# A change to a kernel

A Trainium2 kernel in raw Bass for eight cores. Each change is traced through the code before it is run; then its result is given, and at the end why.

## The inputs

From the reference program:

~~~python
D_MODEL = 1024
BATCH = 4
SEQ = 4096
DEPTH = 1
CHUNK = 64
N_META = 16
Q_BLOCK = 128
D_CONV = 512
CONV_WIDTH = 31
N_HEADS = 8
QK_NOPE = 64
QK_ROPE = 32
V_HEAD = 64
D_ATTN = N_HEADS * V_HEAD
Q_LORA = 384
KV_LORA = 256
ROPE_THETA = 10000.0
D_MIX = D_CONV + D_ATTN
D_IN = 2 * D_CONV + Q_LORA + KV_LORA + QK_ROPE
D_FF = 2816
FFN_CONV_WIDTH = 3
EPS = 1e-6
NEG = -1e30
def setup_inputs(seed: int = 0) -> dict:
    key = jax.random.key(seed)
    ks = jax.random.split(key, 24)
    f32 = jnp.float32
    def nrm(k, shape, scale):
        return jax.random.normal(k, shape, f32) * scale
    def gain(k, shape):
        return 1.0 + 0.02 * jax.random.normal(k, shape, f32)
    L = DEPTH
    return {
        'x': jax.random.normal(ks[0], (BATCH, SEQ, D_MODEL), f32),
        'meta_tokens': nrm(ks[1], (N_META, D_MODEL), 1.0),
        'mix_norm_g': gain(ks[2], (L, D_MODEL)),
        'w_in': nrm(ks[3], (L, D_MODEL, D_IN), D_MODEL ** -0.5),
        'q_norm_g': gain(ks[4], (L, Q_LORA)),
        'w_uq': nrm(ks[5], (L, Q_LORA, N_HEADS * (QK_NOPE + QK_ROPE)), Q_LORA ** -0.5),
        'kv_norm_g': gain(ks[6], (L, KV_LORA)),
        'w_ukv': nrm(ks[7], (L, KV_LORA, N_HEADS * (QK_NOPE + V_HEAD)), KV_LORA ** -0.5),
        'conv_w': nrm(ks[8], (L, CONV_WIDTH, D_CONV), CONV_WIDTH ** -0.5),
        'conv_b': nrm(ks[9], (L, D_CONV), 0.02),
        'conv_ln_g': gain(ks[10], (L, D_CONV)),
        'conv_ln_b': nrm(ks[11], (L, D_CONV), 0.02),
        'conv_out_g': gain(ks[12], (L, D_CONV)),
        'attn_out_g': gain(ks[13], (L, D_ATTN)),
        'w_out': nrm(ks[14], (L, D_MIX, D_MODEL), D_MIX ** -0.5),
        'ffn_norm_g': gain(ks[15], (L, D_MODEL)),
        'w_ffn_up': nrm(ks[16], (L, D_MODEL, 2 * D_FF), D_MODEL ** -0.5),
        'ffn_conv_w': nrm(ks[17], (L, FFN_CONV_WIDTH, 2 * D_FF), FFN_CONV_WIDTH ** -0.5),
        'ffn_conv_b': nrm(ks[18], (L, 2 * D_FF), 0.02),
        'w_ffn_down': nrm(ks[19], (L, D_FF, D_MODEL), D_FF ** -0.5),
        'final_norm_g': gain(ks[20], (D_MODEL,)),
    }
~~~

## The kernel

This version passes the check below. Parts that the changes do not touch are left out, as marked.

~~~python
import numpy as np
import ml_dtypes
from contextlib import ExitStack
import concourse.bass as bass
import concourse.mybir as mybir
from concourse.bass_utils import run_bass_kernel_spmd
F32 = mybir.dt.float32
BF = mybir.dt.bfloat16
AF = mybir.ActivationFunctionType
ALU = mybir.AluOpType
D = 1024
SEG = 512
SEGW = SEG + 2
NQ = 4 * SEGW
HALO = 32
NOWN = 2048
NPRE = 2048
NMETA = 16
NK = NPRE + NMETA + NOWN
KOWN = NPRE + NMETA
EPS = 1e-6
SCALE = 96 ** -0.5
NEGM = -30000.0
V_GOUT = 0
V_CB = 8
V_LG = V_CB + 16
V_LB = V_LG + 16
V_FW = V_LB + 16
V_FB = V_FW + 132
NV = V_FB + 44
class Arena:
    def __init__(self, nc, lo=16512, hi=229344):
        self.nc = nc
        self.lo = lo
        self.hi = hi
        self.n = 0
    def _size(self, shape, dt):
        n = 1
        for x in shape[1:]:
            n *= x
        b = n * (2 if dt == BF else 4)
        return (b + 31) // 32 * 32
    def up(self, name, shape, dt=F32):
        sz = self._size(shape, dt)
        off = self.lo
        self.lo += sz
        assert self.lo <= self.hi, ("SBUF overflow", name, self.lo, self.hi)
        self.n += 1
        return self.nc.alloc_sbuf_tensor_at("%s_%d" % (name, self.n), list(shape), dt, offset=off)
    def down(self, name, shape, dt=F32):
        sz = self._size(shape, dt)
        self.hi -= sz
        assert self.lo <= self.hi, ("SBUF overflow", name, self.lo, self.hi)
        self.n += 1
        return self.nc.alloc_sbuf_tensor_at("%s_%d" % (name, self.n), list(shape), dt, offset=self.hi)
def blocks_of(n, bs=128):
    return [(r, min(bs, n - r)) for r in range(0, n, bs)]
def build():
    nc = bass.Bass("TRN2", target_bir_lowering=False)
    es = ExitStack()
    def dram(name, shape, dt=F32, out=False):
        return nc.dram_tensor(name, list(shape), dt, kind="ExternalOutput" if out else "ExternalInput")
# ... lines 63 to 88 left out
    h1_d = nc.dram_tensor("h1_spill", [NOWN, D], F32, kind="Internal")
    A = Arena(nc)
# ... lines 91 to 94 left out
    phase_mean = cpat[:, 36:164]
    vecs = A.up("vecs", [128, NV])
# ... lines 97 to 108 left out
    ps = es.enter_context(nc.psum_tensor("ps", [128, 8, 512], F32))
# ... lines 110 to 120 left out
    R = A.up("R", [128, 16, 4, 136], BF)
    mark_R = A.lo
    T = A.up("T", [128, 16, 36, 32], BF)
# ... lines 124 to 131 left out
    uTh = A.up("uTh", [128, 4, 128], BF)
# ... lines 133 to 141 left out
    A.lo = mark_swT
    uT = A.up("uT", [128, 4, 4, 4, 128], BF)
    A.lo = mark_wuq
    xts += [A.up("xt%d" % (3 + i), [128, D]) for i in range(2)]
    NX = len(xts)
    A.lo = mark_R
# ... lines 148 to 159 left out
    wstage = [A.up("wst%d" % i, [128, 512]) for i in range(2)]
    A.lo, A.hi = mark1, top_hi
    y1 = A.up("y1", [128, 16, 128])
    ybf = A.up("ybf", [128, 16, 132], BF)
    ysq = A.up("ysq", [128, 16, 132], BF)
    cstat = A.up("cstat", [128, 3, 132])
    A.lo = mark1 + 24288
    y0 = A.up("y0", [128, 16, 132])
    y2 = A.up("y2", [128, 16, 128])
    ys = [y0, y1, y2, y0]
    A.lo = mark1 + 24288
    swsq = A.up("swsq", [128, 16, 132], BF)
    A.lo = mark_persist
    A.hi = top_hi
# ... lines 174 to 179 left out
    A.lo = top_hi - 4 * 4096
    gffn = A.up("gffn", [128, D])
    xt5 = [A.up("xt5_%d" % i, [128, D]) for i in range(3)]
    A.lo = mark_act + 4 * 4096
# ... lines 184 to 188 left out
    A.lo = mark_swT
    accs = [[A.up("acc%d_%d" % (i, z), [128, SEG]) for z in range(2)] for i in range(3)]
    sgs = [A.up("sg%d" % i, [128, SEG]) for i in range(2)]
    A.lo = nT2_lo = mark_persist + 4096
# ... lines 193 to 197 left out
    def sem(name):
        return es.enter_context(nc.semaphore(name))
# ... lines 200 to 222 left out
    def units_of(b):
        return [n for n in (kv_at.get(b), q_at.get(b)) if n is not None]
# ... lines 225 to 227 left out
    GL = []
# ... lines 229 to 232 left out
    def on_dve(b):
        return b < 17 and b % 2 == 1
    def n_dve(b):
        return sum(on_dve(x) for x in range(b))
    def n_act(b):
        return b - n_dve(b)
# ... lines 239 to 253 left out
    s_relh = sem("halo_phases_placed")
# ... lines 255 to 273 left out
    s_glu = sem("glu_done")
    END1 = [(s_nT, n_act(NB1)), (s_nTb, n_dve(NB1)), (s_latT, NU1), (s_lat, NU1), (s_glu, 20), (s_pltr, NU1), (s_pglu, 20), (s_nb, NB1)]
    CU = [(s, v) for s in range(3) for v in range(4)] + [(3, -1)] + [(3, v) for v in range(4)]
    STAT_AFTER = {5: 0, 9: 1, 13: 2}
    NORM_AFTER = {7: 0, 11: 1, 14: 2}
    s_pcv = sem("conv_product")
    s_y = sem("conv_biased")
    s_ybf = sem("conv_bf16")
    s_ysq = sem("conv_squared")
    s_pstat = sem("ln_sums")
    s_mean = sem("ln_mean_copied")
    s_m2a = sem("ln_mean_squared")
    s_var = sem("ln_var_steps")
    s_sq2 = sem("ln_root")
    s_rs = sem("ln_rstd")
    s_t1 = sem("ln_centred")
    s_t2 = sem("ln_scaled")
    s_hz = sem("ln_halo_steps")
# ... lines 292 to 295 left out
    s_rsT = sem("swish_rstd_placed")
    def last_conv_unit(s):
        return max(x for x, cu in enumerate(CU) if cu[0] == s)
    def tok_cols(tile, halo, kc, k, r):
        return halo[:, kc, :] if k < 0 else tile[:, kc, k * SEG + r:k * SEG + r + 128]
    s_ropeq = sem("ropeq_loaded")
    s_wst = [sem("wout_staged%d" % i) for i in range(2)]
    s_wout = sem("wout_scaled")
    s_msk = sem("mask_rows_loaded")
# ... lines 305 to 307 left out
    v_cols = [kb * 128 for kb in range(16)] + [NPRE] + [KOWN + kb * 128 for kb in range(16)]
    def key_unit(pr, c0, eng):
        return ("K", pr, c0, NMETA if c0 == NPRE else SEG, eng)
    def value_unit(pr, i):
        return ("V", pr, v_sets[i], NMETA if i == 4 else 128, "dve")
    def query_unit(h, k):
        return ("Q", h, k, 8 if k < 0 else SEG, "dve")
    def attention_units(h):
        us = []
        hb = [(kb * 128, 128, kb) for kb in range(16)] + [(NPRE, NMETA, 16)] + [(KOWN + kb * 128, 128, 17 + kb) for kb in range(12)]
        for k in range(4):
            banks = []
            for j in range(k):
                banks += [[(j * 512 + r, 128, 96, j * 4 + r // 128, 0)] for r in range(0, 512, 128)]
                banks += [[(KOWN + j * 512 + r, 128, 96, 17 + j * 4 + r // 128, 0)] for r in range(0, 512, 128)]
            banks += [[(k * 512 + r, 128, 97, k * 4 + r // 128, 0)] for r in range(0, 512, 128)]
            dia = [(KOWN + k * 512 + 128 * d, 128, 105, 17 + k * 4 + d, 128 * d) for d in range(4)]
            banks += [[dia[0]], [dia[1], dia[3]], [(NPRE, NMETA, 96, 16, 0)], [dia[2]]]
            ng = len(banks) // 2
            for gi in range(ng):
                grp = []
                for bk in range(2):
                    c0 = 0
                    for (kc0, nk, K, bi, qo) in banks[2 * gi + bk]:
                        grp.append((kc0, nk, K, bi, qo, bk * 512 + c0))
                        c0 += SEG - qo
                us.append(("G", h, k, grp, gi == 0, gi == ng - 1))
            us.append(("E", h, k))
        us.append(("H", h, -1, hb, True, True))
        us.append(("E", h, -1))
        return us
    def evictions(un):
        return 1 if un[0] in ("V", "S") or (un[0] == "Q" and un[2] < 0) else 2 if un[0] == "K" else 3
    def spread(us, extra):
        out, done, g, spent = [], 0, 0, 0
        ng = sum(x[0] == "G" for x in us)
        total = sum(evictions(x) for x in extra)
        for x in us:
            out.append(x)
            if x[0] == "G":
                g += 1
                while done < len(extra) and spent * ng < total * g:
                    out.append(extra[done])
                    spent += evictions(extra[done])
                    done += 1
        return out + extra[done:]
    def slot_units(h, k):
        return [x for x in attention_units(h) if x[2] == k]
    def slot_supply(pr, h, k, eng):
        return [key_unit(pr, k * SEG, eng), query_unit(h, k), key_unit(pr, KOWN + k * SEG, eng), value_unit(pr, k), value_unit(pr, 5 + k)]
    U3 = slot_supply(0, 0, 0, "act") + [key_unit(0, NPRE, "act"), value_unit(0, 4)]
    for k in range(3):
        U3 += spread(slot_units(0, k), slot_supply(0, 0, k + 1, "act"))
    U3 += spread(slot_units(0, 3), [query_unit(0, -1)] + [query_unit(1, k) for k in (0, 1, 2, 3, -1)])
    U3 += slot_units(0, -1)
    for h in range(1, 8):
# ... lines 364 to 371 left out
        mixed = []
        for i in range(max(len(supply), len(more))):
            mixed += supply[i:i + 1] + more[2 * i:2 * i + 2]
        mixed += more[2 * max(len(supply), len(more)):]
        if h == 1:
            mixed = [y for i, x in enumerate(mixed) for y in ([("S", i // 4 - 1, None, None, "dve"), x] if i in (4, 8, 12, 16) else [x])]
        U3 += spread(attention_units(h), mixed)
    gidx, eidx, slot, nprod_at = {}, {}, {}, {}
    slot_user = []
# ... lines 381 to 409 left out
    NG, NE = len(gidx), len(eidx)
    bank7_before = {u: bank7[i - 1] for i, u in enumerate(bank7) if i >= 1}
    def needed(un):
        _, h, k, grp, first, last = un
        tiles = {(m[0] // SEG * SEG if m[0] < NPRE else NPRE if m[0] == NPRE else KOWN + (m[0] - KOWN) // SEG * SEG) for m in grp}
        us = [supply_of[("K", h // 2, c0)] for c0 in tiles] + [supply_of[("Q", h, k)]]
        return (max([act_at[x] for x in us if x in act_at], default=0), max([kv_at3[x] for x in us if x in kv_at3], default=0),
                max(q_at3[x] for x in us if x in q_at3))
    def needed_values(un):
        return max(kv_at3[supply_of[("V", un[1] // 2, m[2] if un[0] == "H" else m[3])]] for m in un[3])
# ... lines 420 to 434 left out
    NSP = [5, 6, 5]
    NPROD = len(nprod_at)
    DOWN_BANK = [4, 0, 2, 6]
    def up_bank(m):
        return 2 * ((m + 1) % 3)
    UPU = [(j, k) for j in range(22) for k in range(4)]
# ... lines 441 to 476 left out
    def sp_program(e):
# ... lines 478 to 480 left out
        for b, (src, row, nb, r0, g, kcol, wcol, ck, cq) in enumerate(B1):
# ... lines 482 to 488 left out
            if b == 3:
                e.dma_start(cpat[:], cpat_d.ap()).then_inc(s_cpat, 16)
                e.dma_start(vecs[:], vecs_d.ap()).then_inc(s_vecs, 16)
            if b == 5:
                e.dma_start(gq[:], gq_d.ap()).then_inc(s_gq, 16)
            if b == 29:
                e.wait_ge(s_glu, 4)
                for f in range(4):
                    for gm in range(4):
                        for i in range(4):
                            e.dma_start(R[f * 32:f * 32 + 32, 4 * i + gm, :, 0:8],
                                        uTh[gm * 32:gm * 32 + 32, i, f * 32:f * 32 + 32].rearrange("c (s n) -> c s n", s=4)).then_inc(s_relh, 16)
        for s in range(4):
            e.wait_ge(s_glu, 8 + 4 * s)
            for f in range(4):
                for gm in range(4):
                    e.dma_start(R[f * 32:f * 32 + 32, gm:16:4, s, 8:136], uT[gm * 32:gm * 32 + 32, :, s, f, :]).then_inc(s_rel[s], 16)
        for (s, v) in END1:
            e.wait_ge(s, v)
        for i in range(4):
            e.dma_start(KTs[i][64:96, :], krotT[:, :]).then_inc(s_msk, 16)
            e.dma_start(KTs[i][96:113, :], maskk_d.ap()).then_inc(s_msk, 16)
            e.dma_start(QTs[i][96:113, :, :].rearrange("p k c -> p (k c)"), maskq_d.ap()).then_inc(s_msk, 16)
# ... lines 512 to 522 left out
        for c in range(2):
            for g in range(16):
                e.dma_start(swH[g % 4 * 32:g % 4 * 32 + 32, g // 4, c:8:2], swHp[64 + 32 * c:96 + 32 * c, g, :], allow_slow_non_contiguous=True).then_inc(s_swT, 16)
        e.wait_ge(s_swr, 1)
        for f in range(4):
            for r in range(4):
                e.dma_start(statc[f * 32:f * 32 + 32, 2, 1 + r:17:4], rs_out[r * 32:r * 32 + 32, f:16:4], allow_slow_non_contiguous=True).then_inc(s_rsT, 16)
        for c in range(2):
            e.dma_start(statc[c:8:2, 2, 0:1], rs_out[0:4, 16 + c:17 + c]).then_inc(s_rsT, 16)
        for n in range(16):
            if n >= 2:
                e.wait_ge(s_wout, n - 1)
            kc, hf = n // 2, n % 2
            e.dma_start(wstage[n % 2][:], wout_d.ap()[:, kc, hf * 512:(hf + 1) * 512]).then_inc(s_wst[n % 2], 16)
        e.wait_ge(s_prod, NPROD)
        e.dma_start(gfin[:], gfin_d.ap()).then_inc(s_gains5, 16)
# ... lines 539 to 572 left out
    def pool_program(e):
# ... lines 574 to 577 left out
        for t in range(STEPS1):
            b = t - 6
            if 0 <= b < NB1:
                nb = B1[b][2]
                for n in units_of(b):
                    e.wait_ge(s_usq, n + 1)
                    e.tensor_scalar(statu[:nb, 3 * n + 1:3 * n + 2], statu[:nb, 3 * n:3 * n + 1], EPS, None, ALU.add).then_inc(s_ume, 1)
                    e.wait_ge(s_ume, n + 1)
                    e.tensor_tensor(statu[:nb, 3 * n + 2:3 * n + 3], statu[:nb, 3 * n + 1:3 * n + 2], mhalf[:nb, 0:1], ALU.pow).then_inc(s_urc, 1)
            b = t - 1
            if 0 <= b < NB1:
                nb = B1[b][2]
                e.wait_ge(s_xsq, b + 1)
                e.tensor_scalar(stat1[:nb, 3 * b + 1:3 * b + 2], stat1[:nb, 3 * b:3 * b + 1], EPS, None, ALU.add).then_inc(s_xme, 1)
                e.wait_ge(s_xme, b + 1)
                e.tensor_tensor(stat1[:nb, 3 * b + 2:3 * b + 3], stat1[:nb, 3 * b + 1:3 * b + 2], mhalf[:nb, 0:1], ALU.pow).then_inc(s_xrc, 1)
# ... lines 594 to 603 left out
        for (s, v) in END1:
            e.wait_ge(s, v)
        for x, (s, v) in enumerate(CU):
            if s >= 1 and x != 13:
                e.wait_ge(s_pstat, s)
            e.wait_ge(s_y, x + 1)
            if v < 0:
                e.tensor_copy(ybf[:, :, 128:132], ys[s][:, :, 128:132]).then_inc(s_ybf, 1)
            else:
                e.tensor_copy(ybf[:, 4 * v:4 * v + 4, 0:128], ys[s][:, 4 * v:4 * v + 4, 0:128]).then_inc(s_ybf, 1)
        e.wait_ge(s_pcv, 17)
        for i in range(2):
            e.memset(Vts[i][:, :, :, 64:65], 1.0).then_inc(s_mem3, 1)
        nw = 0
        for u in sorted(list(q_at3) + [s_at[s] - 10.5 for s in s_at] + [s_at[3] + 2.5]):
            if u == s_at[3] + 2.5:
                e.wait_ge(s_kvd, kv_at3[s_at[3]])
                e.tensor_tensor(rs_out[:, 0:16], rs_in[:, 0:16], mhalf[:, 0:1].broadcast_to([128, 16]), ALU.pow)
                e.tensor_tensor(rs_out[0:4, 16:18], rs_in[0:4, 16:18], mhalf[0:4, 0:1].broadcast_to([4, 2]), ALU.pow).then_inc(s_swr, 1)
                e.wait_ge(s_swr, 1)
                continue
# ... lines 625 to 639 left out
            QT = QTs[h % 4]
# ... lines 641 to 760 left out
                    mm = e.transpose(psb[:, b % 2, kc * 128:kc * 128 + nb], nbs[b % 2][:nb, kc * 128:(kc + 1) * 128], ident[:nb, :nb])
                mm.then_inc(s_ptr, 1)
    def pe_stats(e, s):
        w = 132 if s == 3 else 128
        e.wait_ge(s_ybf, last_conv_unit(s) + 1)
        e.wait_ge(s_ysq, last_conv_unit(s) + 1)
        if s >= 1:
            e.wait_ge(s_m2a, s)
            e.wait_ge(s_var, 2 * s)
        for g in range(16):
            e.matmul(ps[:, 5, 0:w], phase_mean, ybf[:, g, 0:w], start=(g == 0), stop=(g == 15), skip_group_check=True)
        for g in range(16):
            mm = e.matmul(ps[:, 5, 256:256 + w], phase_mean, ysq[:, g, 0:w], start=False, stop=(g == 15), skip_group_check=True)
        mm.then_inc(s_pstat, 1)
    def pe_stage2(e):
        e.wait_ge(s_nT, n_act(NB1))
        e.wait_ge(s_nTb, n_dve(NB1))
        e.wait_ge(s_latT, NU1)
        e.wait_ge(s_lat, NU1)
        e.wait_ge(s_relh, 16 * 64)
        for x, (s, v) in enumerate(CU):
            if v == 0:
                e.wait_ge(s_rel[s], 16 * 16)
            if s == 0:
                e.wait_ge(s_T, 4 * v + 4)
            if x >= 5:
                e.wait_ge(s_y, x - 4)
            if v < 0:
                for g in range(16):
                    for m in range(1, 9):
                        mm = e.matmul(ps[:, x % 5, g * 4:g * 4 + 4], T[:, g, 4 * m:4 * m + 4, :].rearrange("p a b -> p (a b)"), R[:, g, :, m - 1],
                                      start=(g == 0 and m == 1), stop=(m == 8), skip_group_check=True)
            else:
                for gi in range(4):
                    g = 4 * v + gi
                    for m in range(9):
                        mm = e.matmul(ps[:, x % 5, gi * 128:gi * 128 + 128], T[:, g, 4 * m:4 * m + 4, :].rearrange("p a b -> p (a b)"), R[:, g, s, m:m + 128],
                                      start=(gi == 0 and m == 0), stop=(m == 8), skip_group_check=True)
            mm.then_inc(s_pcv, 1)
            if x in STAT_AFTER:
                if x == 5:
                    e.wait_ge(s_cpat, 16)
                    e.wait_ge(s_plat, NU1)
                pe_stats(e, STAT_AFTER[x])
    def pe_attention(e):
        e.wait_ge(s_w3, 16 * 7)
        e.wait_ge(s_y, 17)
        e.wait_ge(s_glu, 20)
        have = [0, 0, 0, 0]
        for t in range(len(U3) + 4):
            u = t
            if u in nprod_at:
                un = U3[u]
                if u in slot:
                    r = slot[u]
                    bank = 2 * (r % 3)
                    if r >= 3:
                        v = slot_user[r - 3]
                        if v in gidx:
                            e.wait_ge(s_exp, gidx[v] + 1)
                        else:
                            e.wait_ge(s_pact, act_at[v])
# ... lines 823 to 857 left out
            elif u in gidx:
                r = slot[u]
                b0 = 2 * (r % 3)
                if gidx[u] == 0:
                    pe_stats(e, 3)
                if r % 3 == 2 and r < 6:
                    e.wait_ge(s_m2a, 4)
                    e.wait_ge(s_var, 8)
                if r >= 3:
                    v = slot_user[r - 3]
                    if v in gidx:
                        e.wait_ge(s_exp, gidx[v] + 1)
                    else:
                        e.wait_ge(s_pact, act_at[v])
                kind, h, k, grp, first, last = U3[u]
                KT, QT = KTs[h % 4], QTs[h % 4]
# ... lines 874 to 897 left out
            if u in gidx:
# ... lines 899 to 902 left out
                e.wait_ge(s_exp, g + 1)
                if g == 0:
                    e.wait_ge(s_mem3, 2)
                nv = needed_values(U3[u])
                if nv > have[3]:
                    e.wait_ge(s_kvd, nv)
                    have[3] = nv
# ... lines 910 to 960 left out
    def pe_up(e):
        for m in range(3, 88):
            pe_up_unit(e, m)
# ... lines 964 to 1002 left out
    def pe_program(e):
        pe_stage1(e)
        pe_stage2(e)
        pe_attention(e)
        pe_mix(e)
        pe_up(e)
        pe_down(e)
    def act_stage1(e):
        glu_at = {gl[4] + 1: m for m, gl in enumerate(GL)}
        for t in range(STEPS1):
            b = t - 8
            if 0 <= b < NB1:
                nb, kcol, wcol = B1[b][2], B1[b][5], B1[b][6]
                for n in units_of(b):
# ... lines 1017 to 1022 left out
                    else:
# ... lines 1024 to 1026 left out
                        else:
                            src = psb[:, tb, 0:384].rearrange("p (k t) -> p k t", k=3)
                            e.activation(cqnT[:, :, wcol:wcol + nb], src, AF.Copy).then_inc(s_latT, 1)
            if t in glu_at:
                m = glu_at[t]
                ntok = GL[m][3]
                e.wait_ge(s_pglu, m + 1)
                if m >= 2:
                    e.wait_ge(s_glu, m - 1)
                e.activation(sig_sb[m % 2][:, 0:ntok], ps[:, 7, 0:ntok], AF.Sigmoid).then_inc(s_sig, 1)
            b = t - 6
            if 0 <= b < NB1:
                nb = B1[b][2]
                for n in units_of(b):
                    w = 256 if U1[n][1] == "kv" else 384
                    e.wait_ge(s_plat, n + 1)
                    if n >= 1:
                        e.wait_ge(s_usq, n)
                    e.activation(junku[:nb, 0:w], ps[:nb, 4 + n % 2, 0:w], AF.Square, scale=w ** -0.5, accum_out=statu[:nb, 3 * n + 0:3 * n + 1]).then_inc(s_usq, 1)
            b = t - 4
            if 0 <= b < NB1 and not on_dve(b):
# ... lines 1048 to 1053 left out
                src = psb[:, b % 2, :].rearrange("p (k t) -> p k t", k=8)[:, :, 0:nb]
                e.activation(nTs[g % 3][:, :, r0:r0 + nb], src, AF.Copy).then_inc(s_nT, 1)
            b = t - 1
            if 0 <= b < NB1:
                nb = B1[b][2]
                e.wait_ge(s_x[b % NX], 16 * (b // NX + 1))
                if b >= 1:
                    e.wait_ge(s_xsq, b)
                e.activation(junk[:nb], xts[b % NX][:nb], AF.Square, scale=D ** -0.5, accum_out=stat1[:nb, 3 * b + 0:3 * b + 1]).then_inc(s_xsq, 1)
    def act_square_unit(e, x):
        s, v = CU[x]
        if s >= 1 and x != 13:
            e.wait_ge(s_pstat, s)
        e.wait_ge(s_y, x + 1)
        if v < 0:
            e.activation(ysq[:, :, 128:132], ys[s][:, :, 128:132], AF.Square).then_inc(s_ysq, 1)
        else:
            e.activation(ysq[:, 4 * v:4 * v + 4, 0:128], ys[s][:, 4 * v:4 * v + 4, 0:128], AF.Square).then_inc(s_ysq, 1)
    def act_root(e, s):
        w = 132 if s == 3 else 128
        e.wait_ge(s_var, 2 * s + 2)
        e.activation(cstat[:, 1, 0:w], cstat[:, 1, 0:w], AF.Sqrt).then_inc(s_sq2, 1)
    def act_moments(e, s):
        w = 132 if s == 3 else 128
        e.wait_ge(s_pstat, s + 1)
        if s >= 1:
            e.wait_ge(s_t1, 2 * s)
            e.wait_ge(s_rs, s)
        e.activation(cstat[:, 0, 0:w], ps[:, 5, 0:w], AF.Copy).then_inc(s_mean, 1)
        e.activation(cstat[:, 1, 0:w], ps[:, 5, 0:w], AF.Square).then_inc(s_m2a, 1)
    def act_swish(e, s):
        for g in range(16):
            if g % 8 == 0:
                e.wait_ge(s_t2, 2 * s + g // 8 + 1)
            e.activation(R[:, g, s, 8:136], ys[s][:, g, 0:128], AF.Silu, bias=vecs[:, V_LB + g:V_LB + g + 1],
                         scale=vecs[:, V_LG + g:V_LG + g + 1]).then_inc(s_sw, 1)
        if s == 3:
            e.wait_ge(s_hz, 2)
            e.activation(swHp[:], ys[s][:, :, 128:132], AF.Silu).then_inc(s_swh, 1)
    def act_stage2(e):
        for (s, v) in END1:
            e.wait_ge(s, v)
        e.wait_ge(s_vecs, 16)
        for x in range(6):
            act_square_unit(e, x)
        act_moments(e, 0)
        act_square_unit(e, 6)
        act_root(e, 0)
        act_square_unit(e, 7)
        act_swish(e, 0)
        act_square_unit(e, 8)
        act_square_unit(e, 9)
        act_moments(e, 1)
        act_square_unit(e, 10)
        act_root(e, 1)
        act_square_unit(e, 11)
        act_swish(e, 1)
        act_square_unit(e, 12)
        act_square_unit(e, 13)
        act_moments(e, 2)
        act_square_unit(e, 14)
        act_root(e, 2)
        act_square_unit(e, 15)
        act_square_unit(e, 16)
    def act_attention(e):
        for u, un in enumerate(U3):
            if u in gidx and gidx[u] == 0:
                act_moments(e, 3)
                act_root(e, 3)
            if u in gidx and gidx[u] == 4:
                act_swish(e, 2)
                act_swish(e, 3)
            if u in act_at:
                _, pr, c0, n, eng = un
                e.wait_ge(s_prod, nprod_at[u])
                for i in range(2):
                    ev = e.activation(KTs[2 * pr % 4 + i][0:64, c0:c0 + n], ps[64 * i:64 * i + 64, 2 * (slot[u] % 3), 0:n], AF.Copy)
                ev.then_inc(s_pact, 1)
                continue
            if un[0] not in ("G", "H"):
                continue
            kind, h, k, grp, first, last = un
            g = gidx[u]
            b0 = 2 * (slot[u] % 3)
            e.wait_ge(s_qk, g + 1)
            if kind == "H":
                if h >= 1:
                    e.wait_ge(s_pv, pv_halo[h - 1])
                e.activation(PTh[:].rearrange("p b c -> p (b c)")[:, 0:232], ps[:, b0, 0:232], AF.Exp, scale=SCALE).then_inc(s_exp, 1)
            else:
                w = grp[-1][5] + SEG - grp[-1][4]
                nk = max(m[1] for m in grp)
                if g >= 3:
                    e.wait_ge(s_pv, g - 2)
                e.activation(PTs[g % 3][:nk, 0:w], ps[:nk, b0:b0 + 2, :].rearrange("p b c -> p (b c)")[:, 0:w], AF.Exp, scale=SCALE).then_inc(s_exp, 1)
    def act_mix(e):
        for (s, v) in END3:
            e.wait_ge(s, v)
        for t in range(NF1 + 4):
            n = t
            if n < NF1:
                nb = F1B[n][2]
                src = ohal[:, :] if n == 0 else otok[:, n - 1, :]
                if n >= 1:
                    e.wait_ge(s_osq, n)
                e.activation(junko[:nb], src, AF.Square, scale=512 ** -0.5, accum_out=statc[:nb, 0, 17 + n:18 + n]).then_inc(s_osq, 1)
                e.wait_ge(s_osq, n + 1)
                e.activation(statc[:nb, 1, 17 + n:18 + n], statc[:nb, 0, 17 + n:18 + n], AF.Identity, bias=EPS).then_inc(s_oms, 1)
# ... lines 1162 to 1222 left out
    def act_program(e):
        act_stage1(e)
        act_stage2(e)
        act_attention(e)
        act_mix(e)
        act_up(e)
        act_down(e)
    def dve_stage1(e):
        e.wait_ge(s_ident, 16)
        glu_at = {gl[4] + 1: m for m, gl in enumerate(GL)}
        for t in range(STEPS1):
# ... lines 1234 to 1244 left out
            if 0 <= b < NB1:
                nb, ck, cq = B1[b][2], B1[b][7], B1[b][8]
                for n in units_of(b):
# ... lines 1248 to 1252 left out
                    if kind == "kv":
# ... lines 1254 to 1266 left out
                        e.wait_ge(s_rope, 6 * k + 5)
                        e.tensor_tensor(kr[:nb, 16:32], rtmp[:nb, 2, :], rtmp[:nb, 3, :], ALU.add).then_inc(s_rope, 1)
                        e.scalar_tensor_tensor(latkv[k % 2][:nb, 0:256], ps[:nb, bank, 0:256], statu[:nb, 3 * n + 2:3 * n + 3], gkv[:nb], ALU.mult, ALU.mult).then_inc(s_lat, 1)
                    else:
# ... lines 1271 to 1297 left out
            if 6 <= t < 22:
                e.tensor_tensor(T[:, t - 6, :, :], chan_eye.unsqueeze(1).broadcast_to([128, 36, 32]),
                                wtab[:, t - 6, :].unsqueeze(2).broadcast_to([128, 36, 32]), ALU.mult).then_inc(s_T, 1)
    def dve_variance(e, s):
        w = 132 if s == 3 else 128
        e.wait_ge(s_m2a, s + 1)
        e.tensor_tensor(cstat[:, 1, 0:w], ps[:, 5, 256:256 + w], cstat[:, 1, 0:w], ALU.subtract).then_inc(s_var, 1)
        e.wait_ge(s_var, 2 * s + 1)
        e.tensor_scalar(cstat[:, 1, 0:w], cstat[:, 1, 0:w], EPS, None, ALU.add).then_inc(s_var, 1)
    def dve_norm(e, s):
        w = 132 if s == 3 else 128
        e.wait_ge(s_sq2, s + 1)
        e.wait_ge(s_mean, s + 1)
        e.reciprocal(cstat[:, 2, 0:w], cstat[:, 1, 0:w]).then_inc(s_rs, 1)
        for hf in range(2):
            y = ys[s][:, 8 * hf:8 * hf + 8, 0:w]
            e.tensor_tensor(y, y, cstat[:, 0, 0:w].unsqueeze(1).broadcast_to([128, 8, w]), ALU.subtract).then_inc(s_t1, 1)
        e.wait_ge(s_rs, s + 1)
        e.wait_ge(s_t1, 2 * s + 2)
        for hf in range(2):
            y = ys[s][:, 8 * hf:8 * hf + 8, 0:w]
            e.tensor_tensor(y, y, cstat[:, 2, 0:w].unsqueeze(1).broadcast_to([128, 8, w]), ALU.mult).then_inc(s_t2, 1)
        if s == 3:
            yh = ys[s][:, :, 128:132]
            e.wait_ge(s_t2, 8)
            e.tensor_tensor(yh, yh, vecs[:, V_LG:V_LG + 16].unsqueeze(2).broadcast_to([128, 16, 4]), ALU.mult).then_inc(s_hz, 1)
            e.wait_ge(s_hz, 1)
            e.tensor_tensor(yh, yh, vecs[:, V_LB:V_LB + 16].unsqueeze(2).broadcast_to([128, 16, 4]), ALU.add).then_inc(s_hz, 1)
    def dve_stage2(e):
        for (s, v) in END1:
            e.wait_ge(s, v)
        e.wait_ge(s_vecs, 16)
        for x, (s, v) in enumerate(CU):
            e.wait_ge(s_pcv, x + 1)
            if x == 12:
                e.wait_ge(s_sw, 16)
            if v < 0:
                e.tensor_tensor(ys[s][:, :, 128:132], ps[:, x % 5, 0:64].rearrange("p (g s) -> p g s", s=4),
                                vecs[:, V_CB:V_CB + 16].unsqueeze(2).broadcast_to([128, 16, 4]), ALU.add).then_inc(s_y, 1)
            else:
                e.tensor_tensor(ys[s][:, 4 * v:4 * v + 4, 0:128], ps[:, x % 5, :].rearrange("p (g n) -> p g n", g=4),
                                vecs[:, V_CB + 4 * v:V_CB + 4 * v + 4].unsqueeze(2).broadcast_to([128, 4, 128]), ALU.add).then_inc(s_y, 1)
            if x in STAT_AFTER:
                dve_variance(e, STAT_AFTER[x])
            if x in NORM_AFTER:
                dve_norm(e, NORM_AFTER[x])
    def dve_attention(e):
        e.wait_ge(s_pcv, 17)
        e.wait_ge(s_sw, 32)
        first_group = min(gidx)
        for t in range(len(U3) + 5):
            if t == first_group + 1:
                dve_variance(e, 3)
                dve_norm(e, 3)
            u = t - 4
            if u in eidx:
                _, h, k = U3[u]
                n = eidx[u]
                bank = 6
                if n == 0:
                    e.wait_ge(s_pstat, 4)
                    e.wait_ge(s_sw, 32)
                if k < 0 and h == 0:
                    e.wait_ge(s_swh, 1)
                rd = rden[n % 2]
                e.wait_ge(s_pv, sum(1 for x in gidx if x < u))
                if k < 0:
                    e.reciprocal(rd[0:8, 0:1], ps[0:8, bank, 64:65]).then_inc(s_orc, 1)
                    e.wait_ge(s_orc, n + 1)
                    e.tensor_scalar(ohal[:, h * 64:(h + 1) * 64], ps[0:8, bank, 0:64], rd[0:8, 0:1], None, ALU.mult).then_inc(s_omul, 1)
                else:
                    pv = ps[:, bank, 0:260].rearrange("p (q d) -> p q d", q=4)
                    e.reciprocal(rd[:, :], pv[:, :, 64]).then_inc(s_orc, 1)
                    e.wait_ge(s_orc, n + 1)
                    e.tensor_tensor(otok[:, 4 * k:4 * k + 4, h * 64:(h + 1) * 64], pv[:, :, 0:64], rd[:, :].unsqueeze(2).broadcast_to([128, 4, 64]), ALU.mult).then_inc(s_omul, 1)
            u = t - 1
            if u in kv_at3 or u in q_at3:
# ... lines 1375 to 1396 left out
                else:
# ... lines 1398 to 1400 left out
                    QT = QTs[h % 4]
# ... lines 1402 to 1501 left out
    def dve_program(e):
        dve_stage1(e)
        dve_stage2(e)
        dve_attention(e)
        dve_mix(e)
        dve_up(e)
        dve_down(e)
# ... lines 1509 to 1516 left out
def _rows(v, n):
    return np.ascontiguousarray(np.asarray(v, np.float32).reshape(n, 128).T)
ORDER = np.arange(512).reshape(4, 32, 4).transpose(0, 2, 1).reshape(512)
HORDER = np.arange(32).reshape(8, 4).T
def _prep_shared(inp):
# ... lines 1522 to 1525 left out
    vecs = np.zeros((128, NV), np.float32)
    gout = np.concatenate([f(inp["conv_out_g"])[0], f(inp["attn_out_g"])[0]])
    vecs[:, V_GOUT:V_GOUT + 8] = _rows(gout, 8)
    phased = lambda v: np.tile(np.asarray(v, np.float32).reshape(16, 32).T, (4, 1))
# ... lines 1530 to 1542 left out
    cpat[:, 0:32] = np.tile(np.eye(32), (4, 1))
# ... lines 1544 to 1570 left out
    lk = np.tile(ORDER, 4) // 64
# ... lines 1572 to 1578 left out
def _cs_table(pos, nblk_rows):
    inv = 1.0 / (10000.0 ** (np.arange(0, 32, 2, dtype=np.float32) / np.float32(32)))
    inv = inv.astype(np.float32)
    out = np.zeros((128, len(pos), 32), np.float32)
    for b, p in enumerate(pos):
        ang = (np.asarray(p, np.float32)[:, None] * inv[None, :]).astype(np.float32)
        out[:len(p), b, 0:16] = np.cos(ang)
        out[:len(p), b, 16:32] = np.sin(ang)
    return out
# ... lines 1588 to 1621 left out
def core_slice(exp, c):
    b, p = c // 2, c % 2
    return np.concatenate([exp[b, (2 * k + p) * 512:(2 * k + p + 1) * 512] for k in range(4)], axis=0)
_NC_CACHE = {}
# ... lines 1626 to 1644 left out
~~~

## The check

Each version is built for the chip and then run in the instruction-level simulator with its race detector on. The run must end, and the outputs must be finite and agree with the reference within bounds. A version can fail by a data race, a semaphore race, a deadlock, NaN or inf, wrong values, a read of memory that it has not written, or a refusal by the build. The simulator fills memory that was never written with NaN and refuses most reads of bytes that still belong to an earlier tile.

## Change 1, to the kernel above

~~~diff
--- before.py
+++ after.py
@@ -160,8 +160,10 @@
     wstage = [A.up("wst%d" % i, [128, 512]) for i in range(2)]
     A.lo, A.hi = mark1, top_hi
     y1 = A.up("y1", [128, 16, 128])
-    ybf = A.up("ybf", [128, 16, 132], BF)
-    ysq = A.up("ysq", [128, 16, 132], BF)
+    ybf = A.up("ybf", [128, 6, 4, 128], BF)
+    ysq = A.up("ysq", [128, 6, 4, 128], BF)
+    ybh = A.up("ybh", [128, 16, 4], BF)
+    ysh = A.up("ysh", [128, 16, 4], BF)
     cstat = A.up("cstat", [128, 3, 132])
     A.lo = mark1 + 24288
     y0 = A.up("y0", [128, 16, 132])
@@ -274,8 +276,14 @@
     s_glu = sem("glu_done")
     END1 = [(s_nT, n_act(NB1)), (s_nTb, n_dve(NB1)), (s_latT, NU1), (s_lat, NU1), (s_glu, 20), (s_pltr, NU1), (s_pglu, 20), (s_nb, NB1)]
     CU = [(s, v) for s in range(3) for v in range(4)] + [(3, -1)] + [(3, v) for v in range(4)]
-    STAT_AFTER = {5: 0, 9: 1, 13: 2}
-    NORM_AFTER = {7: 0, 11: 1, 14: 2}
+    STAT_AFTER = {5: 0, 9: 1, 12: 2}
+    s_ysp = sem("conv_squared_pool")
+    def on_pool(x):
+        return CU[x][1] in (1, 3)
+    def squares(x, pool):
+        return sum(on_pool(y) == pool for y in range(x + 1))
+    def slot_free(s, v):
+        return (4 * s + v - 6) // 4 + 1
     s_pcv = sem("conv_product")
     s_y = sem("conv_biased")
     s_ybf = sem("conv_bf16")
@@ -355,8 +363,10 @@
         return [x for x in attention_units(h) if x[2] == k]
     def slot_supply(pr, h, k, eng):
         return [key_unit(pr, k * SEG, eng), query_unit(h, k), key_unit(pr, KOWN + k * SEG, eng), value_unit(pr, k), value_unit(pr, 5 + k)]
-    U3 = slot_supply(0, 0, 0, "act") + [key_unit(0, NPRE, "act"), value_unit(0, 4)]
-    for k in range(3):
+    U3 = [key_unit(0, 0, "act"), query_unit(0, 0), key_unit(0, KOWN, "act"), value_unit(0, 0)]
+    U3 += spread(slot_units(0, 0), [key_unit(0, NPRE, "act"), value_unit(0, 5), value_unit(0, 4), key_unit(0, SEG, "act"), query_unit(0, 1)])
+    U3 += [key_unit(0, KOWN + SEG, "act"), value_unit(0, 1), value_unit(0, 6)]
+    for k in range(1, 3):
         U3 += spread(slot_units(0, k), slot_supply(0, 0, k + 1, "act"))
     U3 += spread(slot_units(0, 3), [query_unit(0, -1)] + [query_unit(1, k) for k in (0, 1, 2, 3, -1)])
     U3 += slot_units(0, -1)
@@ -373,8 +383,8 @@
         for i in range(max(len(supply), len(more))):
             mixed += supply[i:i + 1] + more[2 * i:2 * i + 2]
         mixed += more[2 * max(len(supply), len(more)):]
-        if h == 1:
-            mixed = [y for i, x in enumerate(mixed) for y in ([("S", i // 4 - 1, None, None, "dve"), x] if i in (4, 8, 12, 16) else [x])]
+        if h == 2:
+            mixed = [y for i, x in enumerate(mixed) for y in ([("S", i // 3 - 1, None, None, "dve"), x] if i in (3, 6, 9, 12) else [x])]
         U3 += spread(attention_units(h), mixed)
     gidx, eidx, slot, nprod_at = {}, {}, {}, {}
     slot_user = []
@@ -491,13 +501,12 @@
                 e.dma_start(vecs[:], vecs_d.ap()).then_inc(s_vecs, 16)
             if b == 5:
                 e.dma_start(gq[:], gq_d.ap()).then_inc(s_gq, 16)
-            if b == 29:
-                e.wait_ge(s_glu, 4)
-                for f in range(4):
-                    for gm in range(4):
-                        for i in range(4):
-                            e.dma_start(R[f * 32:f * 32 + 32, 4 * i + gm, :, 0:8],
-                                        uTh[gm * 32:gm * 32 + 32, i, f * 32:f * 32 + 32].rearrange("c (s n) -> c s n", s=4)).then_inc(s_relh, 16)
+        e.wait_ge(s_glu, 4)
+        for f in range(4):
+            for gm in range(4):
+                for i in range(4):
+                    e.dma_start(R[f * 32:f * 32 + 32, 4 * i + gm, :, 0:8],
+                                uTh[gm * 32:gm * 32 + 32, i, f * 32:f * 32 + 32].rearrange("c (s n) -> c s n", s=4)).then_inc(s_relh, 16)
         for s in range(4):
             e.wait_ge(s_glu, 8 + 4 * s)
             for f in range(4):
@@ -505,6 +514,7 @@
                     e.dma_start(R[f * 32:f * 32 + 32, gm:16:4, s, 8:136], uT[gm * 32:gm * 32 + 32, :, s, f, :]).then_inc(s_rel[s], 16)
         for (s, v) in END1:
             e.wait_ge(s, v)
+        e.wait_ge(s_relh, 16 * 64)
         for i in range(4):
             e.dma_start(KTs[i][64:96, :], krotT[:, :]).then_inc(s_msk, 16)
             e.dma_start(KTs[i][96:113, :], maskk_d.ap()).then_inc(s_msk, 16)
@@ -604,13 +614,16 @@
         for (s, v) in END1:
             e.wait_ge(s, v)
         for x, (s, v) in enumerate(CU):
-            if s >= 1 and x != 13:
-                e.wait_ge(s_pstat, s)
+            if v >= 0 and 4 * s + v >= 6:
+                e.wait_ge(s_pstat, slot_free(s, v))
             e.wait_ge(s_y, x + 1)
             if v < 0:
-                e.tensor_copy(ybf[:, :, 128:132], ys[s][:, :, 128:132]).then_inc(s_ybf, 1)
+                e.tensor_copy(ybh[:], ys[s][:, :, 128:132]).then_inc(s_ybf, 1)
             else:
-                e.tensor_copy(ybf[:, 4 * v:4 * v + 4, 0:128], ys[s][:, 4 * v:4 * v + 4, 0:128]).then_inc(s_ybf, 1)
+                y = ys[s][:, 4 * v:4 * v + 4, 0:128]
+                e.tensor_copy(ybf[:, (4 * s + v) % 6, :, :], y).then_inc(s_ybf, 1)
+                if on_pool(x):
+                    e.tensor_tensor(ysq[:, (4 * s + v) % 6, :, :], y, y, ALU.mult).then_inc(s_ysp, 1)
         e.wait_ge(s_pcv, 17)
         for i in range(2):
             e.memset(Vts[i][:, :, :, 64:65], 1.0).then_inc(s_mem3, 1)
@@ -761,16 +774,19 @@
                     mm = e.transpose(psb[:, b % 2, kc * 128:kc * 128 + nb], nbs[b % 2][:nb, kc * 128:(kc + 1) * 128], ident[:nb, :nb])
                 mm.then_inc(s_ptr, 1)
     def pe_stats(e, s):
-        w = 132 if s == 3 else 128
-        e.wait_ge(s_ybf, last_conv_unit(s) + 1)
-        e.wait_ge(s_ysq, last_conv_unit(s) + 1)
+        x = last_conv_unit(s)
+        e.wait_ge(s_ybf, x + 1)
+        e.wait_ge(s_ysq, squares(x, False))
+        e.wait_ge(s_ysp, squares(x, True))
         if s >= 1:
             e.wait_ge(s_m2a, s)
             e.wait_ge(s_var, 2 * s)
-        for g in range(16):
-            e.matmul(ps[:, 5, 0:w], phase_mean, ybf[:, g, 0:w], start=(g == 0), stop=(g == 15), skip_group_check=True)
-        for g in range(16):
-            mm = e.matmul(ps[:, 5, 256:256 + w], phase_mean, ysq[:, g, 0:w], start=False, stop=(g == 15), skip_group_check=True)
+        for (c0, full, halo) in ((0, ybf, ybh), (256, ysq, ysh)):
+            for g in range(16):
+                mm = e.matmul(ps[:, 6, c0:c0 + 128], phase_mean, full[:, (4 * s + g // 4) % 6, g % 4, :], start=(c0 == 0 and g == 0), stop=(g == 15), skip_group_check=True)
+            if s == 3:
+                for g in range(16):
+                    mm = e.matmul(ps[:, 6, c0 + 128:c0 + 132], phase_mean, halo[:, g, :], start=False, stop=(g == 15), skip_group_check=True)
         mm.then_inc(s_pstat, 1)
     def pe_stage2(e):
         e.wait_ge(s_nT, n_act(NB1))
@@ -804,7 +820,7 @@
                 pe_stats(e, STAT_AFTER[x])
     def pe_attention(e):
         e.wait_ge(s_w3, 16 * 7)
-        e.wait_ge(s_y, 17)
+        e.wait_ge(s_y, 16)
         e.wait_ge(s_glu, 20)
         have = [0, 0, 0, 0]
         for t in range(len(U3) + 4):
@@ -859,10 +875,8 @@
                 r = slot[u]
                 b0 = 2 * (r % 3)
                 if gidx[u] == 0:
+                    e.wait_ge(s_y, 17)
                     pe_stats(e, 3)
-                if r % 3 == 2 and r < 6:
-                    e.wait_ge(s_m2a, 4)
-                    e.wait_ge(s_var, 8)
                 if r >= 3:
                     v = slot_user[r - 3]
                     if v in gidx:
@@ -903,6 +917,8 @@
                 e.wait_ge(s_exp, g + 1)
                 if g == 0:
                     e.wait_ge(s_mem3, 2)
+                    e.wait_ge(s_m2a, 4)
+                    e.wait_ge(s_var, 8)
                 nv = needed_values(U3[u])
                 if nv > have[3]:
                     e.wait_ge(s_kvd, nv)
@@ -1062,13 +1078,13 @@
                 e.activation(junk[:nb], xts[b % NX][:nb], AF.Square, scale=D ** -0.5, accum_out=stat1[:nb, 3 * b + 0:3 * b + 1]).then_inc(s_xsq, 1)
     def act_square_unit(e, x):
         s, v = CU[x]
-        if s >= 1 and x != 13:
-            e.wait_ge(s_pstat, s)
+        if v >= 0 and 4 * s + v >= 6:
+            e.wait_ge(s_pstat, slot_free(s, v))
         e.wait_ge(s_y, x + 1)
         if v < 0:
-            e.activation(ysq[:, :, 128:132], ys[s][:, :, 128:132], AF.Square).then_inc(s_ysq, 1)
+            e.activation(ysh[:], ys[s][:, :, 128:132], AF.Square).then_inc(s_ysq, 1)
         else:
-            e.activation(ysq[:, 4 * v:4 * v + 4, 0:128], ys[s][:, 4 * v:4 * v + 4, 0:128], AF.Square).then_inc(s_ysq, 1)
+            e.activation(ysq[:, (4 * s + v) % 6, :, :], ys[s][:, 4 * v:4 * v + 4, 0:128], AF.Square).then_inc(s_ysq, 1)
     def act_root(e, s):
         w = 132 if s == 3 else 128
         e.wait_ge(s_var, 2 * s + 2)
@@ -1079,8 +1095,8 @@
         if s >= 1:
             e.wait_ge(s_t1, 2 * s)
             e.wait_ge(s_rs, s)
-        e.activation(cstat[:, 0, 0:w], ps[:, 5, 0:w], AF.Copy).then_inc(s_mean, 1)
-        e.activation(cstat[:, 1, 0:w], ps[:, 5, 0:w], AF.Square).then_inc(s_m2a, 1)
+        e.activation(cstat[:, 0, 0:w], ps[:, 6, 0:w], AF.Copy).then_inc(s_mean, 1)
+        e.activation(cstat[:, 1, 0:w], ps[:, 6, 0:w], AF.Square).then_inc(s_m2a, 1)
     def act_swish(e, s):
         for g in range(16):
             if g % 8 == 0:
@@ -1094,34 +1110,30 @@
         for (s, v) in END1:
             e.wait_ge(s, v)
         e.wait_ge(s_vecs, 16)
-        for x in range(6):
-            act_square_unit(e, x)
+        act_square_unit(e, 0)
+        act_square_unit(e, 2)
+        act_square_unit(e, 4)
         act_moments(e, 0)
         act_square_unit(e, 6)
         act_root(e, 0)
-        act_square_unit(e, 7)
         act_swish(e, 0)
         act_square_unit(e, 8)
-        act_square_unit(e, 9)
         act_moments(e, 1)
         act_square_unit(e, 10)
         act_root(e, 1)
-        act_square_unit(e, 11)
         act_swish(e, 1)
         act_square_unit(e, 12)
+        act_moments(e, 2)
         act_square_unit(e, 13)
-        act_moments(e, 2)
-        act_square_unit(e, 14)
         act_root(e, 2)
         act_square_unit(e, 15)
-        act_square_unit(e, 16)
     def act_attention(e):
         for u, un in enumerate(U3):
             if u in gidx and gidx[u] == 0:
+                act_swish(e, 2)
                 act_moments(e, 3)
                 act_root(e, 3)
-            if u in gidx and gidx[u] == 4:
-                act_swish(e, 2)
+            if u in gidx and gidx[u] == 5:
                 act_swish(e, 3)
             if u in act_at:
                 _, pr, c0, n, eng = un
@@ -1301,28 +1313,34 @@
     def dve_variance(e, s):
         w = 132 if s == 3 else 128
         e.wait_ge(s_m2a, s + 1)
-        e.tensor_tensor(cstat[:, 1, 0:w], ps[:, 5, 256:256 + w], cstat[:, 1, 0:w], ALU.subtract).then_inc(s_var, 1)
+        e.tensor_tensor(cstat[:, 1, 0:w], ps[:, 6, 256:256 + w], cstat[:, 1, 0:w], ALU.subtract).then_inc(s_var, 1)
         e.wait_ge(s_var, 2 * s + 1)
         e.tensor_scalar(cstat[:, 1, 0:w], cstat[:, 1, 0:w], EPS, None, ALU.add).then_inc(s_var, 1)
-    def dve_norm(e, s):
+    def dve_centre(e, s):
         w = 132 if s == 3 else 128
         e.wait_ge(s_sq2, s + 1)
         e.wait_ge(s_mean, s + 1)
         e.reciprocal(cstat[:, 2, 0:w], cstat[:, 1, 0:w]).then_inc(s_rs, 1)
         for hf in range(2):
             y = ys[s][:, 8 * hf:8 * hf + 8, 0:w]
+            if hf == 0:
+                e.wait_ge(s_ysq, squares(last_conv_unit(s), False))
+                e.wait_ge(s_ysp, squares(last_conv_unit(s), True))
+                e.wait_ge(s_ybf, last_conv_unit(s) + 1)
             e.tensor_tensor(y, y, cstat[:, 0, 0:w].unsqueeze(1).broadcast_to([128, 8, w]), ALU.subtract).then_inc(s_t1, 1)
-        e.wait_ge(s_rs, s + 1)
-        e.wait_ge(s_t1, 2 * s + 2)
-        for hf in range(2):
-            y = ys[s][:, 8 * hf:8 * hf + 8, 0:w]
-            e.tensor_tensor(y, y, cstat[:, 2, 0:w].unsqueeze(1).broadcast_to([128, 8, w]), ALU.mult).then_inc(s_t2, 1)
-        if s == 3:
-            yh = ys[s][:, :, 128:132]
-            e.wait_ge(s_t2, 8)
-            e.tensor_tensor(yh, yh, vecs[:, V_LG:V_LG + 16].unsqueeze(2).broadcast_to([128, 16, 4]), ALU.mult).then_inc(s_hz, 1)
-            e.wait_ge(s_hz, 1)
-            e.tensor_tensor(yh, yh, vecs[:, V_LB:V_LB + 16].unsqueeze(2).broadcast_to([128, 16, 4]), ALU.add).then_inc(s_hz, 1)
+    def dve_scale(e, s, hf):
+        w = 132 if s == 3 else 128
+        if hf == 0:
+            e.wait_ge(s_rs, s + 1)
+            e.wait_ge(s_t1, 2 * s + 2)
+        y = ys[s][:, 8 * hf:8 * hf + 8, 0:w]
+        e.tensor_tensor(y, y, cstat[:, 2, 0:w].unsqueeze(1).broadcast_to([128, 8, w]), ALU.mult).then_inc(s_t2, 1)
+    def dve_halo_gain(e):
+        yh = ys[3][:, :, 128:132]
+        e.wait_ge(s_t2, 8)
+        e.tensor_tensor(yh, yh, vecs[:, V_LG:V_LG + 16].unsqueeze(2).broadcast_to([128, 16, 4]), ALU.mult).then_inc(s_hz, 1)
+        e.wait_ge(s_hz, 1)
+        e.tensor_tensor(yh, yh, vecs[:, V_LB:V_LB + 16].unsqueeze(2).broadcast_to([128, 16, 4]), ALU.add).then_inc(s_hz, 1)
     def dve_stage2(e):
         for (s, v) in END1:
             e.wait_ge(s, v)
@@ -1337,10 +1355,15 @@
             else:
                 e.tensor_tensor(ys[s][:, 4 * v:4 * v + 4, 0:128], ps[:, x % 5, :].rearrange("p (g n) -> p g n", g=4),
                                 vecs[:, V_CB + 4 * v:V_CB + 4 * v + 4].unsqueeze(2).broadcast_to([128, 4, 128]), ALU.add).then_inc(s_y, 1)
-            if x in STAT_AFTER:
-                dve_variance(e, STAT_AFTER[x])
-            if x in NORM_AFTER:
-                dve_norm(e, NORM_AFTER[x])
+            if x in (6, 10, 13):
+                dve_variance(e, (x - 5) // 4 if x < 13 else 2)
+            if x in (7, 11, 14):
+                dve_centre(e, (x - 7) // 4 if x < 14 else 2)
+            if x in (7, 11):
+                dve_scale(e, (x - 7) // 4, 0)
+                dve_scale(e, (x - 7) // 4, 1)
+        dve_scale(e, 2, 0)
+        dve_scale(e, 2, 1)
     def dve_attention(e):
         e.wait_ge(s_pcv, 17)
         e.wait_ge(s_sw, 32)
@@ -1348,7 +1371,12 @@
         for t in range(len(U3) + 5):
             if t == first_group + 1:
                 dve_variance(e, 3)
-                dve_norm(e, 3)
+            if t == first_group + 3:
+                dve_centre(e, 3)
+            if t in (first_group + 4, first_group + 5):
+                dve_scale(e, 3, t - first_group - 4)
+            if t == first_group + 6:
+                dve_halo_gain(e)
             u = t - 4
             if u in eidx:
                 _, h, k = U3[u]
~~~

### Trace

1. Hunks in order.
- `ybf`, `ysq` become six-slot rings `[128,6,4,128]`; `ybh`, `ysh` are added; `cstat` moves.
- `STAT_AFTER` sets x=12 for s=2; `s_ysp`, `on_pool`, `squares` and `slot_free` are new; `NORM_AFTER` goes.
- `U3` starts its first group earlier; the `S` units move to h==2.
- SP: the halo DMAs leave `b == 29` for after the loop; `s_relh` 1024 is awaited before the KT loads.
- Pool: ring copies, squares of odd v.
- PE: stats move from bank 5 to bank 6; `s_y` 17 becomes 16 at attention entry and 17 before stats 3; the `m2a`/`var` waits move to the first PV.
- ACT: squares only for non-pool units, moments read bank 6, swish 2 runs at group 0 and swish 3 at group 5.
- DVE: norm is split into centre, scale and halo gain.

2. Space. Offsets from mark1: y1 takes 8192, ybf 6·4·128·2 = 6144, ysq 6144, ybh 128, ysh 128, so cstat covers 20736 to 22320. y0 starts at 24288, so these do not touch it. What stage-3 tensors share 18224 to 22320 is in left-out lines. ybf and ysq are dead once `s_pstat` reaches 4, and cstat after scale 3. The first `otok` eviction waits for `s_pstat` 4, and comes on DVE after those steps (step 9).

3. Ring reuse. Is a slot rewritten before PE has read it? Unit n = 4s+v takes slot n%6, replacing n-6, whose s is (n-6)//4. n=6: wait 1. n=11: 5//4+1 = 2. n=12: 2. n=15: 9//4+1 = 3. Each equals the stats pass that reads the old tenant. Six is even, so odd slots belong to Pool and even ones to ACT for ysq; Pool writes all of ybf. Both wait `s_pstat`. Closed.

4. Counts. Pool squares x = 1,3,5,7,9,11,14,16: eight. ACT calls 0,2,4,6,8,10,12,13,15: nine. `squares(3)` gives 2 and 2, `squares(11)` 6 and 6, `squares(16)` 9 and 8. Every count that `pe_stats` and `dve_centre` await is supplied, each semaphore by one engine in order. Pool's `tensor_tensor` reads SBUF fp32 and writes SBUF bf16; it touches no PSUM, which the Trainium skill forbids to that engine.

5. Stage 2 deadlock. ACT does 0,2,4, then moments 0 waits `s_pstat` 1. PE gives it after x=5, needing ybf 4, ysq 2, ysp 2. Root 0 waits `s_var` 2, which DVE produces after x=6; ACT's square 6 needs `s_y` 7, issued just before that. Centre 0 follows x=7 and needs root 0. Swish 0 needs scale 0, also after x=7. In the middle: PE stats 1 after x=9 needs `m2a` 1 and `s_var` 2; both precede. Last: PE stats 2 after x=12 needs ybf 12, ysq 6, ysp 6; ACT has squared 10 before swish 1, and Pool's n up to 11 need `s_pstat` 2 only. Variance 2 follows x=13, root 2 follows square 13, centre 2 follows x=14. DVE's x=12 wait for `s_sw` 16 needs swish 0, done earlier on ACT. No cycle.

6. In-place centring. Could centring change y while Pool or ACT still reads it? The hf==0 branch waits `s_ysq`, `s_ysp` and `s_ybf` through the segment's last unit, and covers both halves. For s=3 it asks 9, 8 and 17, the halo included. cstat rows 0 and 1 are rewritten by moments only after `s_t1` 2s and `s_rs` s. Scale waits `s_rs` and `s_t1`, so DVE's own read-after-write is held.

7. Bank 6 at the start. Stage 1 may have used bank 6 (PE stage 1 is left out). PE's stage 2 itself does not wait `s_glu` 20. But `pe_stats` waits `s_ybf`, and Pool passed all of `END1`, with `s_glu` 20, `s_pltr` and `s_latT`, before its first copy. That orders any such reader before the first write. Accumulation: `start` is true only for c0==0, g==0; per the Trainium skill's PSUM page it clears the bits of the whole bank in the written quadrants. Columns 256.. and the halo columns 128:132 and 384:388 then overwrite first and add after. The output covers all four quadrants. ACT reads first and DVE's variance waits `s_m2a`, so no collision between them.

8. `s_y` 16. Conv unit 16 uses bank 1, unit 15 bank 0, unit 12 bank 2, unit 14 bank 4. The printed act eviction of the first two K units reads banks 0 and 2, if slots are numbered in list order; `s_y` 16 covers those. The first group, slot 2, uses banks 4 and 5 and follows `s_y` 17. Bank 5 no longer holds stats; its latent readers are ordered by `s_lat`. PV then overwrites bank 6, and the g==0 branch waits `s_m2a` 4 and `s_var` 8, after both readers.

9. Attention order by hand. `U3`: 0 K, 1 Q, 2 K own, 3 V. Slot units for k=0 are four G and one E; extras cost 2,1,1,2,3 = 9. After G0: K meta and V5; after G1: V4 and K(512); after G2: Q1; then G3, E at 13; K, V1, V6 at 14 to 16; G4 at 17. G2 needs own keys (index 2) and V5 (index 6), G3 the meta keys (5) and V4 (8): all earlier.
 `first_group` is 4. DVE: variance 3 at t=5, centre at 7, scales at 8 and 9, halo gain at 10. ACT at G0: swish 2 (its scales ran in stage 2), moments 3, root 3 awaiting `s_var` 8 from t=5. `pe_stats` 3 stands ahead of G0's query wait, so t=5 does not depend on the group. ACT's swish 3 at group 5 awaits t=10 of DVE; up to there DVE evicts units no later than index 9, none needing group 5. The first E is at DVE t=17, after t=10. No cycle.

10. Writes by swish. Swish 2 writes R[:, :, 2, 8:136], whose conv readers finished before `s_y` 12; the halo unit reads columns 0:8 only. K evictions now run possibly before DVE has added conv unit 16's bias, though not before its matmuls end; SP fills rows of the same KT tiles during stage 2, so those columns are free of T and R.

11. SP. Halo DMAs after the loop need `s_glu` 4; PE waits `s_relh` 1024, from 64 DMAs of 16. The new SP wait has the same complete total.

12. `S` units at h==2, at mixed indices 3,6,9,12, give s = 0..3 if mixed has at least 13 entries; its supply is left out. swsq lies over y0, dead after swish 3, in head 0. The pool body for `S` is left out.

13. Weighing: no fault follows from the printed lines. The riskiest new access is stats in bank 6, closed by `e.wait_ge(s_var, 8)` at g==0 and by Pool's `END1`. Remaining doubt lies in the overlay under cstat's new place and in the unseen h==2 supply. The forecast is a pass.

Verdict before the run: it passes the check (chance of passing: 80 in 100).

### Result

The version passed the check. It also gave the right result on a Trainium2 chip.

## Why change 1 passed

A near version failed with a data race:

~~~text
RaceCondition: Single-core race (core 0)
WRITE(QT1_58_100) without proper synchronization with prior op READ(uTh_33_75) that updates halo_phases_placed to 208, but this WRITE only waited on halo_phases_placed >= 0. Both are SDMA packets (numbered per (queue, engine) ring, over the whole run, in the order their producers registered them): prior is packets on HWDGE queue of SP (qSPDynamicHW) engines 0,1,2,3,4,5,6,7,8,9,10,11,12,13,14,15 (#53 on engine 0); current is packets on HWDGE queue of SP (qSPDynamicHW) engines 0 (#174 on engine 0): the two DMAs spray these bytes over their engines differently (or the simulator does not know whic [cut]
[cut]
~~~

From that version to this one:

~~~diff
--- before.py
+++ after.py
@@ -515,4 +515,5 @@
         for (s, v) in END1:
             e.wait_ge(s, v)
+        e.wait_ge(s_relh, 16 * 64)
         for i in range(4):
             e.dma_start(KTs[i][64:96, :], krotT[:, :]).then_inc(s_msk, 16)
~~~

The easiest place to break was the moved halo copy. In the kernel before the change its 64 DMAs were issued at `if b == 29:`; now they follow the block loop, closer to the loads that fill the attention tiles. They read `uTh`. The near version's message gives the prior op as `READ(uTh_33_75)`, counted on `halo_phases_placed`, and the later one as `WRITE(QT1_58_100)` with a wait of `>= 0`. So a `QTs` tile evidently shares bytes with `uTh`; the placement itself is not printed.

Both DMAs stand on SP's queue. The message says that they spray these bytes over their engines differently, or that the simulator does not know something that the cut hides, and the Trainium skill's DMA page says that nothing orders DMAs across engines except a completion semaphore. The waits of `END1` name no `s_relh`, and PE's `e.wait_ge(s_relh, 16 * 64)` does not hold SP.

The added SP line `e.wait_ge(s_relh, 16 * 64)` stands before the first `KTs`/`QTs` load. The loops make 4·4·4 = 64 DMAs of 16, so 1024 is the full total and is met only when every read of `uTh` has finished. In the kernel before the change no SP wait on `s_relh` is printed either; the copies were issued earlier, and what ordered them there is not printed.

The trace in hindsight. The forecast was right, but the deciding place got one line. Step 11 checked the total, 64 · 16 = 1024, and that is correct; it never asked which later write the wait holds back, namely the `QTs` load over `uTh`. Step 13 named "stats in bank 6" as the riskiest access, while the run of the near version points to the halo copy.

The indices and costs of step 9 recount as written, and no unit up to index 9 needs group 5.

Steps 2, 8 and 12 rested partly on left-out lines: the overlay under `cstat`, slot numbering, and the h==2 supply. The pass settles these doubts for the simulator, and the right result on the chip agrees.

To carry over. When DMAs that read a buffer are moved later on a queue, check that the issuing engine knows their reads complete, most simply by a wait for their full completion count, before any DMA that may rewrite those bytes through other engines, since one queue orders a later write after an earlier read only within one engine's ring.
